# A change to a kernel

A Trainium2 kernel in raw Bass. Each change is traced through the code before it is run; then its result is given, and at the end why.

## The inputs

From the reference program:

~~~python
D_MODEL = 1024
BATCH = 1
SEQ = 512
DEPTH = 2
GRID_W = 64
CTX_LEN = 256
HEAD_DIM = 64
GROUP_W = D_MODEL // 4
N_HEADS = GROUP_W // HEAD_DIM
N_KV_HEADS = N_HEADS // 2
GQ = N_HEADS // N_KV_HEADS
KV_W = N_KV_HEADS * HEAD_DIM
IN_W = 5 * GROUP_W + 2 * (GROUP_W + 2 * KV_W)
SHORT_CONV = 3
CONF_CONV = 31
WINDOW = 128
Q_BLOCK = 128
N_EXPERTS = 16
EXPERT_FF = D_MODEL
CAPACITY_FACTOR = 2
ROPE_THETA = 10000.0
EPS = 1e-6
DEPTH_2 = 1
ROPE_THETA_2 = 500000.0
D_FF = 2816
MLA_HEADS = 8
MLA_Q_RANK = 256
MLA_KV_RANK = 128
MLA_NOPE = 64
MLA_ROPE = 32
MLA_V = 64
MLA_WIDTH = MLA_HEADS * MLA_V
DIFF_HEADS = 4
DIFF_HEAD_DIM = 64
DIFF_ROT = DIFF_HEAD_DIM // 4
DIFF_WIDTH = DIFF_HEADS * 2 * DIFF_HEAD_DIM
IN_SPLITS = (MLA_Q_RANK, MLA_KV_RANK, MLA_ROPE, DIFF_WIDTH, DIFF_WIDTH, DIFF_WIDTH, D_MODEL, D_MODEL)
IN_COLS = sum(IN_SPLITS)
_first_inputs = second_inputs
_narrow_inputs = second_inputs
_drawn_inputs = setup_inputs
def setup_inputs(seed=0):
    out = dict(first_inputs(seed))
    for name, value in second_inputs(seed + 1).items():
        if name != "x":
            out[name + "_2"] = value
    return out
def setup_inputs(seed=0):
    import zlib
    import numpy as np
    out = dict(_drawn_inputs(seed))
    spreads = {}
    factors = {'sink': 8.0,
     'q_norm_g': 8.0,
     'k_norm_g': 8.0,
     'diff_lam_q2_2': 7.208,
     'diff_lam_k2_2': 7.208}
    for name, (base, spread) in spreads.items():
        noise = np.random.default_rng([zlib.crc32(name.encode()), seed]).standard_normal(out[name].shape)
        drawn = base * np.exp(spread * noise) if base else spread * noise
        out[name] = __import__('jax').numpy.asarray(drawn.astype(out[name].dtype))
    for name, factor in factors.items():
        out[name] = (out[name] * factor).astype(out[name].dtype)
    return out
~~~

## The kernel

This version passes the check below. Parts that the changes do not touch are left out, as marked.

~~~python
import itertools
from contextlib import ExitStack
import numpy as np
import concourse.bass as bass
from concourse import mybir
F32 = mybir.dt.float32
U32 = mybir.dt.uint32
I32 = mybir.dt.int32
F32R = mybir.dt.float32r
BF16 = mybir.dt.bfloat16
ALU = mybir.AluOpType
ACT = mybir.ActivationFunctionType
AX = mybir.AxisListType
P = 128
D = 1024
KD = D // P
SEQ = 512
CTX = 256
ST = SEQ // P
CT = CTX // P
NTOK = SEQ + CTX
LAYERS = 2
HD = 64
HEADS = 4
# ... lines 25 to 34 left out
SLOTS = 4
SLOT = KD * 512
# ... lines 37 to 40 left out
F_CHUNKS = D_FF // P
# ... lines 42 to 46 left out
D_HEADS, D_ROT = 4, 16
# ... lines 48 to 58 left out
OUT_STEPS = (10, 8)
# ... lines 60 to 72 left out
    def __init__(self, name, layer=0, bank_uses=(), signals=None, units=(), repeat_units=0, **facts):
        self.name, self.layer, self.facts = name, layer, facts
        self.signals = dict(signals or {})
# ... lines 76 to 81 left out
        self.number = 0
    def at(self, signal, n):
        return self.base.get(signal, 0) + n
# ... lines 85 to 87 left out
    for number, stage in enumerate(stages):
        stage.number = number
# ... lines 90 to 92 left out
        stage.base = dict(total)
        stage.first_unit = unit
# ... lines 95 to 100 left out
        self.number, self.kind, self.g, self.main = number, kind, g, main
        self.queries = (0, SEQ) if main else (SEQ, NTOK)
        self.heads = 2 * g
# ... lines 104 to 108 left out
        self.number, self.group, self.qt, self.j = number, group, qt, j
# ... lines 110 to 112 left out
        self.number, self.group, self.kt = number, group, kt
# ... lines 114 to 119 left out
def attention_plan(layer):
    kinds = [(kind, g) for kind in (1, 0) for g in range(2)]
    order = [(kind, g, main) for kind, g in kinds for main in ((True, False) if layer == 0 else (True,))]
    groups, units, steps, events = [], 0, 0, 0
    last, taken = {}, {}
    ahead = 2 if layer == 0 else 1
    for number, (kind, g, main) in enumerate(order):
        group = Group(number, kind, g, main)
# ... lines 128 to 138 left out
        for kt in group.keys:
# ... lines 140 to 142 left out
            for j in (range(2) if main else [None]):
# ... lines 144 to 149 left out
    for group in groups:
        group.later = groups[group.number + ahead] if group.number + ahead < len(groups) else None
        sinks = sum(other.kind == 0 for other in groups[:group.number + ahead])
        early = group.main and group.later and not (group.later.kind == 0 and sinks >= 2)
        group.shift_step = len(group.steps) - 2 if early else len(group.steps) - 1 if group.later else None
# ... lines 155 to 157 left out
        group.rows_at = [sum(counts[:n]) for n in range(len(group.steps) + 1)]
# ... lines 159 to 162 left out
        self.eng, self.sem, self.n, self.turns = eng, sem, 0, 0
# ... lines 164 to 177 left out
def block_one_stages(a):
# ... lines 179 to 185 left out
    for l in range(LAYERS):
        tiles = ST + CT if l == 0 else ST
        all_tiles = ST + CT
        if l == 0:
            stages.append(Stage("ada", l, bank_uses=[2] * 6 + [0, 0],
                                signals=dict({f"tile_loaded{t}": 16 for t in range(all_tiles)}, mean_root=all_tiles, h_ready=all_tiles)))
        else:
            stages.append(Stage("join", l, bank_uses=[1] * BANKS,
                                signals=dict({f"tile_loaded{t}": 16 for t in range(all_tiles)}, mean_root=ST, h_ready=ST,
# ... lines 195 to 197 left out
        groups = n_chunks * parts
# ... lines 199 to 205 left out
        stages.append(Stage("conv_in", l, bank_uses=[(groups - b + banks - 1) // banks for b in range(banks)] + ([CT] * 2 if l else []),
                            units=units, parts=parts, banks=banks,
                            signals=dict(dict(tables_loaded=16 * 5, angles=1, sines=1, lam_sum=1, lam_exp=1, mean_root=CT, h_ready=CT,
# ... lines 209 to 212 left out
        stages.append(Stage(
            "qkv", l, bank_uses=[2 + (VALUES_LAST[l] < all_tiles), 0] * 3 + [all_tiles, all_tiles],
            signals=dict(head_sums=all_tiles, head_roots=all_tiles, qk_ready=all_tiles, x_again=0 if l else 16 * tiles), tiles=tiles,
            units=[(weight_unit(a["w_in"][l], (CONV_COLS + 512 * j, CONV_COLS + 512 * j + 512)), last_pair)
                   for j in range(2)]))
        groups, units, events = attention_plan(l)
# ... lines 219 to 225 stand in the diff
                         score_full=events, prob_ready=events,
                         prob_read=events - sum(len(group.steps[-1].parts) for group in groups if group.kind == 1), mixed=2 * len(groups), mixed_taken=4 * len(groups))))
        stages.append(Stage("conv_out", l, bank_uses=[0] * 6 + [2, 0],
                            signals=dict(centered=1, squared=2, normed=2, w_high=OUT_STEPS[l], w_split=OUT_STEPS[l])))
        stages.append(Stage(
            "w_out", l, tiles=tiles,
            signals=dict(rows_loaded=16 * 3 * (tiles // 2 - 1), projected=tiles, projected_taken=tiles, residual=tiles, out_root=tiles,
# ... lines 233 to 235 left out
        stages.append(Stage("route", l, bank_uses=[0, 1, 0, 1],
                            signals=dict(logits_taken=1, logit_exp=1, affinity=1, ranked=1, indexed=1), tiles=tiles))
        both = tiles > ST
        own = {name: EXPERTS for name in ("x_full", "x_done", "silu_x", "act_x", "act_done", "y_x")}
        if both:
            own.update({name: EXPERTS for name in ("c_full", "c_done", "silu_ctx", "act_c", "y_high", "y_c")})
        own.update({f"piece{i}": 16 * EXPERTS for i in range(8)})
        own.update({f"piece{i}": 8 * EXPERTS for i in range(8, PIECES)})
        own["gates_loaded"] = 64 if both else 32
        for half in range(2):
            own[f"gathered{half}"] = (3 if both else 2) * 8 * EXPERTS
        if both:
            own.update(scattered=2 * 16 * (EXPERTS - 1), y_free=EXPERTS + 1, spread_ready=1)
        else:
            own.update(spread_ready=EXPERTS, spread=ST * (EXPERTS - 1), spread_taken=ST * (EXPERTS - 1))
        stages.append(Stage("experts", l, repeat_units=SLOTS, tiles=tiles, both=both,
                            signals=dict(own, tokens_loaded=16,
                                         gu_read=4 * EXPERTS, d_read=4 * EXPERTS)))
    return stages
def block_two_stages(a):
# ... lines 256 to 262 left out
    def ffn(which):
        units = []
        for u in range((F_CHUNKS + 3) // 4):
            last = min(F_CHUNKS, 4 * u + 4) - 1
            for n, name in enumerate(("gate", "up")):
                reader = ("down_read", DOWN_AHEAD - 1) if last == F_CHUNKS - 1 and n == 0 else (2 * (last % 4) + n, last // 4)
                units.append((unit(a[f"ffn{which}_w_{name}_2"], (0, D), (512 * u, 128 * (last + 1))), reader))
        up = Stage("ffn_up", which, bank_uses=[len(range(b // 2, F_CHUNKS, 4)) for b in range(BANKS)],
                   signals=dict(w_high=2 * F_CHUNKS, w_split=2 * F_CHUNKS, gain_loaded=16), units=units)
# ... lines 272 to 276 left out
        down = Stage("ffn_down", which, bank_uses=[1] * BANKS, units=units,
                     signals=dict(down_read=F_CHUNKS - 1, w_high=F_CHUNKS, w_split=F_CHUNKS, residual=ST, out_root=ST, rows_ready=ST,
# ... lines 279 to 293 left out
    groups = 4 * L_HEADS // 2 + 4 * D_HEADS
    n_units = 2 * groups
    last_pair = (2 * (ST - 1), 0)
    return [
        Stage("join_two", signals=dict(spread=ST, h_taken=ST, mean_root=ST, x_normed=ST, out_root=ST, rows_ready=ST,
                                       turned_full=2 * ST, h_high=2 * ST)),
        *ffn(1),
        Stage("latent_in", bank_uses=[0, 0, 0, 0, ST // 2, ST // 2, ST // 2, ST // 2], signals=dict(latent_root=2 * ST, latent_sum=2 * ST, latent=ST),
              units=[(unit(w_in, (0, D), (0, LATENT)), (4 + (ST - 1) % 2, (ST - 1) // 2))]),
        Stage("latent_qk", bank_uses=[ST, 0, ST, 0, ST, ST, ST, ST], signals=dict(q_rows=ST, k_rows=ST),
              units=[(unit(a["mla_w_uq_2"], (0, Q_RANK), (0, L_HEADS * L_QK)), (0, ST - 1)),
                     (unit(a["mla_w_ukv_2"], (0, KV_RANK), (0, L_HEADS * (NOPE + L_V))), (2, ST - 1))]),
        Stage("attend_two", bank_uses=plan.uses,
              signals=dict(qk_rows=ST, neg_max=n_units, y_sum=4 * D_HEADS, y_root=ST, y_rows=groups),
              units=[(unit(w_in, (0, D), (LATENT + D_W * j, LATENT + D_W * j + D_W)), (0 if j < 2 else 2, ST - 1))
                     for j in range(3)]),
        Stage("merge", bank_uses=[KD // 2] * BANKS,
              signals=dict(gain_loaded=16, merged=KD, w_high=3 * KD, w_split=3 * KD, rows_high=2 * KD, rows_split=2 * KD), units=merge_units),
        Stage("project", bank_uses=[1, 0, 1, 0, 1, 0, 1, 0],
              signals=dict(residual=ST, out_root=ST, rows_ready=ST, turned_full=2 * ST, h_high=2 * ST),
# ... lines 314 to 320 left out
PROJECT_STEPS = 40
class PlanTwo:
    def __init__(self):
# ... lines 324 to 332 left out
        per = PROJECT_STEPS // ST
# ... lines 334 to 351 left out
    def projections(self, step):
        per = 3 * KD * ST
# ... lines 354 to 361 left out
def two_blocks_kernel(nc, a, out, stages):
    with ExitStack() as ctx:
# ... lines 364 to 369 left out
        sem = Semaphores()
# ... lines 371 to 408 left out
        def rounded(name, base, first, *shape):
            return nc.alloc_sbuf_tensor_at(name, [P, *shape], F32R, offset=base + 4 * first)
        low_slots = rounded("low_slots", slots_at, 0, SLOTS, KD, 512)
        at = [0]
# ... lines 413 to 436 left out
        tail_rows = arena[:, at[0] - 4 * D:at[0]].rearrange("p (a b) -> p a b", b=D)
# ... lines 438 to 462 left out
        q_twice = [rounded(f"q_twice{l}", slots_at, (unit + 1) % SLOTS * SLOT, 2, HEADS, SEQ)
                   for l, unit in enumerate(first_slots("qkv"))]
        q_twice_ctx = rounded("q_twice_ctx", X_at, ST * D, 2, HEADS, CTX)
# ... lines 466 to 486 left out
        at[0] = 2 * LEN_A + 2 * LEN_B
# ... lines 488 to 497 left out
        at[0] = at_probs
# ... lines 499 to 522 left out
        at[0] = 0
# ... lines 524 to 532 left out
        at[0] = at_y
# ... lines 534 to 539 left out
        at[0] = 0
# ... lines 541 to 552 left out
        at[0] = 0
# ... lines 554 to 586 left out
        def pe_may_fill(pe, stage, b, use):
            if isinstance(use, int) and stage.at(f"bank{b}", use) == 0:
                return
            pe.wait_ge(sem[f"free{b}"], stage.at(f"bank{b}", use))
# ... lines 591 to 602 left out
        def out_operands(st, n):
            k = OUT_SPLIT[0]
            if n < 2 or n >= 6:
                pair = n % 2
                lo, hi = ((0, 2 * P), None, None, (2 * P, SEQ), (SEQ, NTOK))[n // 2]
                ks = slice(k + 2 * pair, k + 2 * pair + 2)
# ... lines 609 to 611 left out
            ks = slice(k + 2 * pair, k + 2 * pair + 2)
# ... lines 613 to 615 left out
        ffnT_ahead = [rounded(f"ffnT_ahead{n}", slots_at, unit % SLOTS * SLOT + SLOT // 2, DOWN_AHEAD, SEQ)
                      for n, unit in enumerate(ahead_units)]
# ... lines 618 to 639 left out
        def landings(unit):
            return 16 * (unit // SLOTS + 1 - sum(first <= unit for first in held)
                         - sum(other <= unit and (unit - other) % SLOTS == 0 for other in hollow))
# ... lines 643 to 648 left out
        def in_last_group(st, c):
            g = (c + 1) * st.facts["parts"] - 1
            return g % st.facts["banks"], g // st.facts["banks"]
# ... lines 652 to 665 left out
        def enter(eng, stage):
            if stage.number:
                for other in ("scalar", "vector", "gpsimd"):
                    eng.wait_ge(sem[f"{other}_finished"], stage.number)
        def tile_cols(t):
            return slice(t * P, t * P + P)
        block = ctx.enter_context(nc.Block())
        @block.sync
        def _(sp):
            readers = []
            def load(unit, out_in):
                out_, in_ = out_in
                if unit >= SLOTS:
                    name, value = readers[unit - SLOTS]
                    sp.wait_ge(name, value)
                sp.dma_start(out_, in_).then_inc(sem[f"loaded{unit % SLOTS}"], 16)
            sp.wait_ge(sem["gpsimd_steps"], 1)
            sp.dma_start(silu_c[:, :, 0:2], a["c_pair"]).then_inc(sem["c_loaded"], 16)
            def load_ada(first, last):
                for n in range(first, last):
                    if n >= 4:
                        sp.wait_ge(sem["ada_read"], n - 3)
# ... lines 688 to 698 stand in the diff
                    unit = stage.first_unit + j
                    if make is not None:
                        load(unit, make(slot_of(unit)))
                    if unit + 1 < len(ADA_BEHIND):
                        load_ada(ADA_BEHIND[unit], ADA_BEHIND[unit + 1])
                    if isinstance(b, int):
                        readers.append((sem[f"full{b}"], at_bank(stage, b, use)))
                    else:
                        readers.append((sem[b], stage.at(b, use + 1)))
# ... lines 708 to 715 stand in the diff
                def load_piece(expert, i):
                    source = (a["w_gate"], a["w_up"])[i % 2][l] if i < 8 else a["w_down"][l]
                    q = i // 2 if i < 8 else i % 4
# ... lines 719 to 723 left out
                    sp.dma_start(piece_of(stage, i), rows).then_inc(sem[f"piece{i}"], 16)
                def load_gu(e, low):
                    for pair in range(4):
                        if low:
                            sp.wait_ge(sem["gu_read"], stage.at("gu_read", 4 * (low - 1) + pair + 1) + (0 if isinstance(e, int) else (e - low) * 4))
                        load_piece(e, 2 * pair)
                        load_piece(e, 2 * pair + 1)
                def load_down(e, low):
                    for q in range(4):
                        if low >= 2:
                            sp.wait_ge(sem["d_read"], stage.at("d_read", 4 * (low - 2) + q + 1) + (0 if isinstance(e, int) else (e - low) * 4))
                        load_piece(e, 8 + 4 * (low % 2) + q)
                for pair in range(4):
                    name, value = readers[first + pair - SLOTS]
                    sp.wait_ge(name, value)
# ... lines 739 to 741 left out
                sp.wait_ge(sem["vector_finished"], stage.facts["arena_free"])
                load_down(1, 1)
                sp.wait_ge(sem["logits"], projected.at("logits", 1))
                sp.wait_ge(sem["scalar_finished"], stage.facts["arena_free"])
                if l == 0:
                    sp.wait_ge(sem["sums_begun"], projected.at("sums_begun", projected.signals["sums_begun"]))
                else:
                    sp.wait_ge(sem["rows_stored"], projected.at("rows_stored", projected.signals["rows_stored"]))
                load_down(0, 0)
                load_gu(1, 1)
                with sp.Fori(0, EXPERT_PAIRS) as pair:
# ... lines 753 to 758 left out
                for pair in range(4):
                    readers.append((sem["gu_read"], stage.at("gu_read", 4 * (EXPERTS - 1) + pair + 1)))
        @block.tensor
        def _(pe):
            def product(out_, pairs, signal=None):
                for n, (lhsT, rhs) in enumerate(pairs):
# ... lines 765 to 785 left out
            def ada(st):
                def turn_tile(i):
# ... lines 788 to 790 left out
                    for half in range(2):
                        b = 2 * (i % 3) + half
                        pe_may_fill(pe, st, b, i // 3)
                        for c in range(4):
                            mm = pe.transpose(bank[:, b, tile_cols(c)], tail_rows[:, i % 4, tile_cols(4 * half + c)], ident[:, :])
# ... lines 796 to 853 left out
            def join_two(st):
# ... lines 855 to 860 left out
                for n in range(2):
                    pe.wait_ge(sem["w_split"], up.at("w_split", n + 1))
                    up_columns(up, 0, n, slice(0, last * P), None)
# ... lines 864 to 868 left out
            def conv_in(st):
                banks = st.facts["banks"]
                parts = st.facts["parts"]
                for c in range(IN_CHUNKS):
# ... lines 873 to 875 left out
                    for part in range(parts):
# ... lines 877 to 880 left out
                        for k in range(KD):
                            if c == 0:
                                pe.wait_ge(sem[f"in_low{k % 2}"], st.at(f"in_low{k % 2}", KD // 2 * part + k // 2 + 1))
                            for m, (w, x) in enumerate(((high, in_hT_high[st.layer]), (high, in_hT_low), (low, in_hT_high[st.layer]))):
# ... lines 885 to 924 left out
            def attend(st):
                groups = st.facts["groups"]
                def mains_to(group):
                    return sum(other.main for other in groups[:group.number + 1])
                def row_scores(unit):
                    group, qt = unit.group, unit.qt
                    b = unit.pair
# ... lines 932 to 941 stand in the diff
                        if before:
                            pe.wait_ge(sem["sink_row"], st.at("sink_row", before))
                    kT = k_both[:, group.kind, group.g, :]
                    if not group.main:
                        for j in range(2):
                            mm = pe.matmul(bank[:, b, CTX * j:CTX * j + CTX],
                                           q_twice_ctx[:, group.kind, group.heads + j, tile_cols(qt - ST)],
# ... lines 949 to 951 left out
                    q = q_twice[st.layer][:, group.kind, group.heads + unit.j, tile_cols(qt)]
# ... lines 953 to 955 left out
                    else:
                        for n, t in enumerate(local):
# ... lines 958 to 972 left out
                def scores(one):
                    group = one.group
                    if one.first:
                        pe.wait_ge(sem["shift_done"], st.at("shift_done", group.number + 1))
                        if group.main:
                            pe.wait_ge(sem["rows_split"], st.at("rows_split", mains_to(group)))
# ... lines 979 to 981 left out
                    for j, b, event, previous in one.parts:
                        if previous is not None:
                            pe.wait_ge(sem["prob_ready"], st.at("prob_ready", previous + 1))
                        if j is None:
                            out_ = bank[:, b, :].rearrange("p (a n) -> p a n", a=2)
                            pe.matmul(out_, both, q_twice_ctx[:, group.kind, group.heads:group.heads + 2, :], start=True, stop=False)
                            pe.matmul(out_, high, rest[:, group.heads:group.heads + 2, SEQ:NTOK],
# ... lines 989 to 993 left out
                        pe.matmul(bank[:, b, 0:one.hi - one.lo], both, q_twice[st.layer][:, group.kind, group.heads + j, one.lo:one.hi],
                                  start=True, stop=False)
                        mm = pe.matmul(bank[:, b, 0:one.hi - one.lo], high, rest[:, group.heads + j, one.lo:one.hi],
# ... lines 997 to 1001 left out
                def mix(one):
# ... lines 1003 to 1006 left out
                    for j in range(2):
                        b, event = one.parts[j if group.main else 0][1:3]
                        if j == 0 or group.main:
# ... lines 1010 to 1012 left out
                        p = probT[:, b, 0:hi - lo] if group.main else probT[:, b, CTX * j:CTX * j + CTX]
# ... lines 1014 to 1018 left out
                        elif group.main or j:
                            mm.then_inc(sem["prob_read"], 1)
                    if group.kind == 0 and one.last:
                        pe.wait_ge(sem["sink_row"], st.at("sink_row", 2 * sum(other.kind == 0 for other in groups[:group.number + 1])))
# ... lines 1023 to 1137 left out
            def experts(st):
# ... lines 1139 to 1226 left out
                per = 48 if both else 32
# ... lines 1228 to 1257 left out
            def ffn_up(st):
                for c in range(F_CHUNKS):
                    b = 2 * (c % 4)
                    for n in range(2):
# ... lines 1262 to 1265 left out
                        up_columns(st, c, n, slice(0, SEQ), sem[f"full{b + n}"])
# ... lines 1267 to 1475 left out
        def _(act):
# ... lines 1477 to 1495 left out
            def ada(st):
                def take(i):
                    b = 2 * (i % 3)
                    act.wait_ge(sem[f"full{b}"], at_bank(st, b, i // 3))
                    act.activation(HT[:, 0:4, tile_cols(i)], bank[:, b, :].rearrange("p (k n) -> p k n", k=4),
                                   ACT.Copy).then_inc(sem[f"free{b}"], 1)
# ... lines 1502 to 1507 left out
                own = stage_behind(st)
                for c in range(IN_RING[0]):
                    high_columns(own, c)
                for n in range(2 * KD):
                    k, (lo, hi) = in_part(n)
                    act.wait_ge(sem["in_modulated"], own.at("in_modulated", n + 1))
                    act.activation(in_hT_high[0][:, k, lo:hi], HT[:, k, lo:hi], ACT.Copy).then_inc(sem["in_high"], 1)
            def join(st):
                own = stage_behind(st)
# ... lines 1517 to 1521 left out
                for k in range(KD):
                    act.wait_ge(sem[f"free{k}"], at_bank(st, k, 0))
                    act.activation(in_hT_high[1][:, k, 0:SEQ], HT[:, k, 0:SEQ], ACT.Copy).then_inc(sem["in_high"], 1)
# ... lines 1525 to 1534 left out
            def take_high(st, i, banks):
                for half in range(2):
                    act.wait_ge(sem["turned_full"], st.at("turned_full", 2 * i + half + 1))
                    act.activation(hT_high[:, 4 * half:4 * half + 4, tile_cols(i)],
                                   bank[:, banks[half], :].rearrange("p (k n) -> p k n", k=4), ACT.Copy).then_inc(sem["h_high"], 1)
# ... lines 1540 to 1551 left out
            def conv_in(st):
                banks = st.facts["banks"]
                parts = st.facts["parts"]
                for c in range(CONV_COLS // P):
# ... lines 1556 to 1560 left out
                    for part in range(parts if what in (0, 1, 4) else 0):
# ... lines 1562 to 1566 left out
                        dst, func = {0: (conv_a_gate[:, half, lo:hi], ACT.Copy),
                                     1: (conv_a_in[:, half, start:start + hi - lo], ACT.Copy),
# ... lines 1569 to 1574 left out
            def qkv(st):
                def take_values(i):
                    b = 2 * (i % 3)
                    for kind in range(2):
                        ins = act.activation(V_ext[:, i, kind, HD:5 * HD].rearrange("p (g n) -> p g n", g=2)[:, :, 0:HD],
                                             bank[:, b + kind, 384:512].rearrange("p (g n) -> p g n", g=2), ACT.Copy)
                    return ins
                def take_turned(i):
                    keys_only = st.layer == 1 and i >= ST
                    q_ext = Q_ext(st.layer)
                    for kind in range(2):
# ... lines 1586 to 1588 left out
                        for g in range(2):
                            rows = slice(HD * g, HD * g + HD)
                            if not keys_only:
                                act.activation(q_ext[0:HD, kind, 2 * g:2 * g + 2, tile_cols(i)], turned[rows, 0:2, :], ACT.Copy)
                            ins = act.activation(K_ext[0:HD, kind, g, tile_cols(i)], turned[rows, 2, :], ACT.Copy)
                        ins.then_inc(sem[f"free{b}"], 1)
                if st.layer == 0:
                    act.activation(mask_ident[:, :], ident[:, :], ACT.Copy)
                    act.activation(mask_band[:, :, :], band[:, :, :], ACT.Copy)
                for i in range(ST + CT):
# ... lines 1599 to 1604 left out
                    ins = act.activation(z[:, :, lo:384], bank[:, b:b + 2, lo:384], ACT.Copy)
# ... lines 1606 to 1618 left out
            def attend(st):
                groups = st.facts["groups"]
                q_ext = Q_ext(st.layer)
                def take_shift(group):
                    n = group.queries[1] - group.queries[0]
                    act.wait_ge(sem["shift_full"], st.at("shift_full", group.number + 1))
                    if group.kind == 0:
# ... lines 1626 to 1629 left out
                        for j in range(2):
                            act.activation(rows[HD:HD + 1, j, 0:n], bank[0:1, 4 + j, 0:n], ACT.Exp, scale=HD ** -0.5,
                                           bias=sink[0:1, st.layer, group.heads + j:group.heads + j + 1]).then_inc(sem["sink_row"], 1)
                    act.activation(q_low[st.layer][HD:HD + 1, group.kind, group.heads:group.heads + 2, group.queries[0]:group.queries[1]],
                                   bank[0:1, 4:6, 0:n], ACT.Copy).then_inc(sem["shift_done"], 1)
                def round_operands(group):
                    kind, g = group.kind, group.g
                    heads = q_ext[0:HD, kind, 2 * g:2 * g + 2, :]
                    q = q_twice[st.layer][:, kind, 2 * g:2 * g + 2, :]
# ... lines 1639 to 1648 stand in the diff
                    if group.number:
                        act.wait_ge(sem["total_read"], st.at("total_read", group.number))
                    for j in range(2):
                        y, sums = slice(HD * j, HD * j + HD), slice(HD * (1 - j), HD * (1 - j) + HD)
                        act.wait_ge(sem["mixed"], st.at("mixed", 2 * group.number + 1 + j))
                        act.activation(total[y, 0:n], bank[sums, 6 + j, 0:n], ACT.Copy).then_inc(sem["mixed_taken"], 1)
                        act.activation(HT[y, 4 + 2 * group.kind + group.g, cols], bank[y, 6 + j, 0:n], ACT.Copy)                           .then_inc(sem["mixed_taken"], 1)
                def make_taps():
                    made = 0
                    for part, (lo, hi) in enumerate([(0, SEQ)] + ([(SEQ, NTOK)] if st.layer == 0 else [])):
                        for k in range(TAPS_B):
# ... lines 1660 to 1662 left out
                            act.activation(products[:, made % 4, 0:hi - lo], conv_b_in[:, 0, at_k:at_k + hi - lo], ACT.Copy,
# ... lines 1664 to 1666 left out
                def exponentials(one):
                    for j, b, event, previous in one.parts:
                        act.wait_ge(sem["score_full"], st.at("score_full", event + 1))
                        wait_read(previous)
                        n = one.hi - one.lo if one.group.main else SEQ
# ... lines 1672 to 1674 left out
                for group in groups:
                    for one in group.steps:
                        for j, b, event, previous in one.parts:
                            if one.last and group.kind == 1:
                                mixed += 1 if group.main else 2
# ... lines 1680 to 1692 left out
                to_round = [group for group in groups if group.main]
# ... lines 1694 to 1699 left out
                for group in groups:
                    for n, one in enumerate(group.steps):
# ... lines 1702 to 1709 left out
                        if done > 8:
                            for _ in one.parts:
                                next(ready_taps, None)
                            if st.layer == 0 and n % 2 and group.main:
# ... lines 1714 to 1717 left out
            def conv_out(st):
                n = NTOK if st.layer == 0 else SEQ
                out_stage = stage_behind(st)
                def out_high(step_of):
# ... lines 1722 to 1725 left out
                    act.activation(high, whole, ACT.Copy).then_inc(sem["w_high"], 1)
# ... lines 1727 to 1763 left out
            def experts(st):
                both = st.facts["both"]
                def take(e):
                    act.wait_ge(sem["c_full"], st.at("c_full", 1) + e)
                    act.activation(xT_c, bank[:, 1, 0:256], ACT.Copy).then_inc(sem["c_done"], 1)
# ... lines 1769 to 1777 left out
                def outcome(e):
# ... lines 1779 to 1781 left out
                    act.activation(y_high[0:64, :], bank[64:P, 6, :], ACT.Copy).then_inc(sem["y_high"], 1)
# ... lines 1783 to 1899 left out
            def split_merge(st, c, m):
# ... lines 1901 to 1908 left out
                act.activation(merge_high[turn % 4][:, :, :], w[:, :, tile_cols(c % 4)], ACT.Copy).then_inc(sem["w_high"], 1)
            def attend_two(st):
# ... lines 1911 to 1929 left out
                def take_values(i):
                    act.wait_ge(sem["full2"], at_bank(st, 2, i))
                    act.activation(v_diff[:, i, :], bank[:, 2, :], ACT.Copy).then_inc(sem["free2"], 1)
# ... lines 1933 to 1940 left out
                def take_turned(what, i, use):
                    act.wait_ge(sem["full3"], at_bank(st, 3, use))
                    if what == "y":
                        kind, qt, h, _ = units[2 * i]
                        chunk = h // 2 if kind == 0 else 4 + h
                        act.activation(yT[:, chunk, tile_cols(qt)], bank[:, 3, 0:P], ACT.Copy).then_inc(sem["free3"], 1)
# ... lines 1947 to 1968 left out
            def merge(st):
                def rows(source, x):
                    for k in range(KD):
                        act.activation(mergeT_high[source][:, k, :], x[:, k, 0:SEQ], ACT.Copy).then_inc(sem["rows_high"], 1)
# ... lines 1973 to 1991 left out
            for st in stages:
# ... lines 1993 to 2000 left out
                act.activation(done_mark[:, 0:1], eps[:, :], ACT.Copy).then_inc(sem["scalar_finished"], 1)
        @block.vector
        def _(dve):
# ... lines 2004 to 2052 left out
            def ada(st):
# ... lines 2054 to 2058 left out
                for i in range(ST + CT):
# ... lines 2060 to 2063 left out
                    scaled(tail_rows[:, i % 4, :], i, i).then_inc(sem["h_ready"], 1)
# ... lines 2065 to 2067 left out
                own = stage_behind(st)
# ... lines 2069 to 2086 left out
            def join(st):
                own = stage_behind(st)
# ... lines 2089 to 2178 left out
            def qkv(st):
# ... lines 2180 to 2182 left out
                for i in range(ST + CT):
# ... lines 2184 to 2188 left out
                    heads = z[:, 1, h0 * HD:].rearrange("p (h d) -> p h d", d=HD)
                    sq = squares[:, h0 * HD:].rearrange("p (h d) -> p h d", d=HD)
                    dve.wait_ge(sem[f"free{b}"], at_bank(st, b, use))
                    step(dve.tensor_tensor(sq, heads, heads, ALU.mult))
# ... lines 2193 to 2195 left out
                    step(dve.tensor_tensor(heads, heads, per_row(small[:, 16 + h0:22], nh, HD), ALU.mult))
                    step(dve.tensor_tensor(heads, heads, head_gain[:, l, h0:6, :], ALU.mult))
# ... lines 2198 to 2212 left out
                    for kind in range(2):
                        c0 = 384 * kind
                        pieces = [(slice(c0 + 256, c0 + 384), None)]
                        if not keys_only:
                            pieces.append((slice(c0, c0 + 256), "q"))
# ... lines 2218 to 2229 left out
            def attend(st):
                l = st.layer
                groups = st.facts["groups"]
                def maximum(unit):
# ... lines 2234 to 2239 left out
                    if group.main:
# ... lines 2241 to 2251 left out
                    for j in range(2):
                        v, out_ = small[:, raw + j * n:raw + j * n + n], neg_max[:, raw + j * n:raw + j * n + n]
                        if group.kind == 0:
                            h = group.heads + j
                            ins = dve.scalar_tensor_tensor(out_, v, raw_sink[:, h:h + 1], minus_ones[:, 0:n], ALU.max, ALU.mult)
                        else:
                            ins = dve.scalar_tensor_tensor(out_, v, 1.0, minus_ones[:, 0:n], ALU.mult, ALU.mult)
# ... lines 2259 to 2265 stand in the diff
                def taps(chunk, part):
                    lo, hi = (0, SEQ) if part == 0 else (SEQ, NTOK)
                    start = part * (SEQ + 2 * PAD_B)
# ... lines 2269 to 2280 left out
                def outcome(group):
                    n = group.queries[1] - group.queries[0]
                    cols = slice(*group.queries)
# ... lines 2284 to 2289 left out
                for group in groups[:ahead]:
                    if group.main:
# ... lines 2292 to 2294 left out
                for group in groups:
                    units = groups[group.number + ahead].units if group.number + ahead < len(groups) else []
                    if units and units[0].group.main:
# ... lines 2298 to 2330 left out
            def w_out(st):
                tiles, ring = st.facts["tiles"], h_ring.shape[1]
                dve.wait_ge(sem["rows_loaded"], st.at("rows_loaded", st.signals["rows_loaded"]))
# ... lines 2334 to 2356 left out
            def route(st):
# ... lines 2358 to 2378 left out
                for r in range(rounds):
                    ranked = slice(0, lanes if 8 * r < CAP_C else HALF_LANE + EXPERTS)
                    cols, values = slice(8 * r, 8 * r + 8), affT[ranked, :]
# ... lines 2382 to 2385 left out
                first, second, context = slice(0, EXPERTS), slice(HALF_LANE, HALF_LANE + EXPERTS), slice(C_LANE, C_LANE + EXPERTS)
# ... lines 2387 to 2423 left out
            def experts(st):
                both = st.facts["both"]
# ... lines 2426 to 2444 left out
                def outcome(e, half):
                    step.later(dve.tensor_copy(now[:, half:half + 1], gate_of_x[:, bass.ds(e, 1)]))
                    if both:
                        step.later(dve.tensor_copy(now[0:64, 2 + half:3 + half], gate_of_c[0:64, bass.ds(e, 1)]))
                    else:
                        step.later(dve.tensor_copy(now[:, 12 + half:13 + half], token_of_x[:, bass.ds(e, 1)]))
                    step.wait_for(0)
                    if isinstance(e, int) and e == 0:
                        dve.wait_ge(sem["gates_loaded"], st.at("gates_loaded", st.signals["gates_loaded"]))
                        dve.wait_ge(sem["tokens_loaded"], st.at("tokens_loaded", 16))
                    if not both:
                        dve.tensor_scalar(marks[half], token_ids[1], now[:, 12 + half:13 + half], None, ALU.is_equal).then_inc(sem["spread_ready"], 1)
                    dve.wait_ge(sem["d_read"], st.at("d_read", 4) + e * 4)
                    if both:
                        dve.wait_ge(sem["y_free"], st.at("y_free", 1) + e)
                    dve.scalar_tensor_tensor(y_x[:, half, :], bank[:, 5, :], now[:, half:half + 1], moe_gate_x, ALU.mult, ALU.mult)\
# ... lines 2461 to 2564 left out
            def ffn_down(st):
                for k in range(DOWN_AHEAD, F_CHUNKS):
                    split_down(st, k)
                for t in range(ST + 1):
# ... lines 2569 to 2577 left out
                    if t:
# ... lines 2579 to 2581 left out
                        row_norm(tail_rows[:, t - 1, :], t - 1, gain_row[:, :]).then_inc(sem["rows_ready"], 1)
# ... lines 2583 to 2634 left out
            def attend_two(st):
# ... lines 2636 to 2639 left out
                def rows_of_qk(i):
                    heads = qk_diff.rearrange("p (h d) -> p h d", d=HD)
# ... lines 2642 to 2730 left out
            def project(st):
                dve.wait_ge(sem["gain_loaded"], 32)
                for i in range(ST):
# ... lines 2734 to 2738 left out
                    row_norm(tail_rows[:, i, :], i, gain_row[:, :]).then_inc(sem["rows_ready"], 1)
# ... lines 2740 to 2758 left out
        def _(pool):
# ... lines 2760 to 2780 left out
            def ada(st):
# ... lines 2782 to 2786 left out
                for dst, src in constants:
                    pool.dma_start(dst[tuple([slice(None)] * len(dst.shape))], src).then_inc(sem["constants"], 16)
# ... lines 2789 to 2818 left out
                pool.wait_ge(sem["tables_loaded"], st.at("tables_loaded", 16 * 5))
            def attend(st):
                l = st.layer
                parts = [(0, SEQ)] + ([(SEQ, NTOK)] if l == 0 else [])
# ... lines 2823 to 2829 stand in the diff
                        ins = pool.tensor_tensor(rest[:, :, SEQ:NTOK], whole[:, :, SEQ:NTOK], q_twice_ctx[0:HD, kind, heads, :].bitcast(F32),
                                                 ALU.subtract)
                    ins.then_inc(sem["rows_split"], 1)
                query_rest(0)
                for part, (lo, hi) in enumerate(parts):
# ... lines 2835 to 2852 left out
                for part, (lo, hi) in enumerate(parts):
# ... lines 2854 to 2873 left out
            def conv_out(st):
                for t in range(ST, ST + CT if st.layer == 0 else ST):
                    pool.dma_start(X[:, t, :], residual_rows(t)).then_inc(sem["x_again"], 16)
                for row in range(2 if st.layer == 0 else 1):
                    for n, comp in enumerate((2, 4, 3)):
                        pool.dma_start(out_mods[:, 3 * row + n, :], mods_rows[st.layer][row, comp * D:comp * D + D].partition_broadcast(P))\
                            .then_inc(sem["rows_loaded"], 16)
            def w_out(st):
                tiles, ring = st.facts["tiles"], h_ring.shape[1]
# ... lines 2883 to 2892 left out
            def experts(st):
                both = st.facts["both"]
                tail = now.bitcast(U32)
                tokens = st.facts["tiles"] * P
# ... lines 2897 to 2907 left out
                    step(pool.tensor_copy(tail[:, n:n + kinds], index[:, first:first + kinds, bass.ds(e, 1)].rearrange("p a b -> p (a b)")))
                for half in range(2):
                    gather([index[:, n, half:half + 1] for n in range(kinds)], half)
                for row, gate in ((0, moe_gate_x), (1, moe_gate_c)) if both else ((0, moe_gate_x),):
                    n = 64 if row == 0 else 32
                    for h in range(2):
                        pool.dma_start(gate[n * h:n * h + n, :], mods_rows[st.layer][row, 5 * D + 512 * h:5 * D + 512 * h + 512].partition_broadcast(n))\
                            .then_inc(sem["gates_loaded"], 16)
                if st.layer:
                    for n, name in enumerate(("final_g", "ffn1_norm_2")):
                        pool.dma_start(join_gains[:, n, :], a[name].partition_broadcast(P)).then_inc(sem["join_gains"], 16)
                pool.dma_start(token_ids[st.layer], a["token_ids"]).then_inc(sem["tokens_loaded"], 16)
                step.wait_for(0)
                if both:
                    pool.tensor_copy(done_mark[:, 2:3], eps[:, :]).then_inc(sem["y_free"], 2)
# ... lines 2923 to 3045 left out
~~~

## The check

Each version is built for the chip and then run in the instruction-level simulator with its race detector on. The run must end, and the outputs must be finite and agree with the reference within bounds. A version can fail by a data race, a semaphore race, a deadlock, NaN or inf, wrong values, a read of memory that it has not written, or a refusal by the build. The simulator fills memory that was never written with NaN and refuses most reads of bytes that still belong to an earlier tile.

## Change 1, to the kernel above

~~~diff
--- before.py
+++ after.py
@@ -219,7 +219,8 @@
         stages.append(Stage(
             "attend", l, groups=groups,
             signals=dict(rowmax_full=units, rowmax_free=units, neg_max=len(groups), shift_full=len(groups), shift_done=len(groups),
-                         sink_row=2 * sum(group.kind == 0 for group in groups), rounded=(4 if l == 0 else 3) * sum(group.main for group in groups),
+                         sink_row=2 * sum(group.kind == 0 for group in groups), rounded=(3 if l == 0 else 2) * sum(group.main for group in groups),
+                         copied_by_sp=(32 if l == 0 else 16) * sum(group.main for group in groups),
                          rows_high=sum(group.main for group in groups),
                          rows_split=sum(group.main for group in groups),
                          tap_made=TAPS_B * (2 if l == 0 else 1), tap_added=TAPS_B * (2 if l == 0 else 1), total_read=len(groups),
@@ -688,11 +689,25 @@
                     l, third, k = n // (THIRDS * KD), n // KD % THIRDS, n % KD
                     sp.dma_start(ada_pieces[:, n % 4, :], a["ada_w"][l][P * k:P * k + P, 2 * D * third:2 * D * third + 2 * D])\
                         .then_inc(sem[f"ada_piece{n % 4}"], 16)
+            def double_queries(st):
+                per = 3 if st.layer == 0 else 2
+                for number, group in enumerate([group for group in st.facts["groups"] if group.main]):
+                    heads = slice(group.heads, group.heads + 2)
+                    q, q_ctx = q_twice[st.layer][:, group.kind, heads, :], q_twice_ctx[:, group.kind, heads, :]
+                    sp.wait_ge(sem["rounded"], st.at("rounded", per * number + 2))
+                    if number:
+                        sp.wait_ge(sem["copied_by_sp"], st.at("copied_by_sp", (32 if st.layer == 0 else 16) * number))
+                    sp.dma_start(q[HD:P].bitcast(F32), q[0:HD].bitcast(F32)).then_inc(sem["copied_by_sp"], 16)
+                    if st.layer == 0:
+                        sp.wait_ge(sem["rounded"], st.at("rounded", per * number + 3))
+                        sp.wait_ge(sem["copied_by_sp"], st.at("copied_by_sp", 32 * number + 16))
+                        sp.dma_start(q_ctx[HD:P].bitcast(F32), q_ctx[0:HD].bitcast(F32)).then_inc(sem["copied_by_sp"], 16)
             for stage in stages:
                 if stage.name == "ada":
                     load_ada(0, KD)
                 if stage.name == "attend":
                     attended = stage.at("mixed", stage.signals["mixed"])
+                    double_queries(stage)
                 if stage.name == "w_out":
                     sp.wait_ge(sem["mixed"], attended)
                 for j, (make, (b, use)) in enumerate(stage.units):
@@ -708,8 +723,8 @@
                 if stage.name == "ffn_down" and stage.layer == 2:
                     for t in range(ST):
                         sp.wait_ge(sem["rows_ready"], stage.at("rows_ready", t + 1))
-                        sp.dma_start(out[t * P:(t + 1) * P, :], tail_rows[:, t, :]).then_inc(sem["stored"], 16)
-                    sp.wait_ge(sem["stored"], 16 * ST)
+                        sp.dma_start(out[t * P:(t + 1) * P, :], tail_rows[:, t, :]).then_inc(sem["copied_by_sp"], 16)
+                    sp.wait_ge(sem["copied_by_sp"], stage.at("copied_by_sp", 16 * ST))
                 if stage.name != "experts":
                     continue
                 l, first = stage.layer, stage.first_unit
@@ -932,10 +947,10 @@
                     if unit.previous is not None:
                         pe.wait_ge(sem["rowmax_free"], st.at("rowmax_free", unit.previous + 1))
                     if unit is group.units[0] and group.main:
-                        pe.wait_ge(sem["rounded"], st.at("rounded", (4 if st.layer == 0 else 3) * (mains_to(group) - 1) + 3))
+                        pe.wait_ge(sem["copied_by_sp"], st.at("copied_by_sp", (32 if st.layer == 0 else 16) * (mains_to(group) - 1) + 16))
                         pe.wait_ge(sem["rows_high"], st.at("rows_high", mains_to(group)))
                     if unit is group.units[0] and not group.main:
-                        pe.wait_ge(sem["rounded"], st.at("rounded", 4 * mains_to(group)))
+                        pe.wait_ge(sem["copied_by_sp"], st.at("copied_by_sp", 32 * mains_to(group)))
                     if unit is group.units[0] and group.number >= ahead:
                         pe.wait_ge(sem["shift_done"], st.at("shift_done", group.number))
                         before = 2 * sum(other.kind == 0 for other in groups[:group.number])
@@ -1639,10 +1654,8 @@
                     q_ctx = q_twice_ctx[:, kind, 2 * g:2 * g + 2, :]
                     act.activation(k_high[st.layer][0:HD + 1, kind, g, :], K_ext[0:HD + 1, kind, g, :], ACT.Copy).then_inc(sem["rounded"], 1)
                     act.activation(q[0:HD], heads[:, :, 0:SEQ], ACT.Copy).then_inc(sem["rounded"], 1)
-                    act.activation(q[HD:P], heads[:, :, 0:SEQ], ACT.Copy).then_inc(sem["rounded"], 1)
                     if st.layer == 0:
-                        act.activation(q_ctx[0:HD], heads[:, :, SEQ:NTOK], ACT.Copy)
-                        act.activation(q_ctx[HD:P], heads[:, :, SEQ:NTOK], ACT.Copy).then_inc(sem["rounded"], 1)
+                        act.activation(q_ctx[0:HD], heads[:, :, SEQ:NTOK], ACT.Copy).then_inc(sem["rounded"], 1)
                 def take_outcome(group):
                     n = group.queries[1] - group.queries[0]
                     cols = slice(*group.queries)
@@ -2259,7 +2272,7 @@
                     ins.then_inc(sem["neg_max"], 1)
                 def stack_keys(group):
                     mains = sum(other.main for other in groups[:group.number + 1])
-                    dve.wait_ge(sem["rounded"], st.at("rounded", (4 if l == 0 else 3) * (mains - 1) + 1))
+                    dve.wait_ge(sem["rounded"], st.at("rounded", (3 if l == 0 else 2) * (mains - 1) + 1))
                     keys, high, both = [v[:, group.kind, group.g, :] for v in (K_ext, k_high[l], k_both)]
                     step(dve.tensor_tensor(both[HD:P], keys[0:HD], high[0:HD].bitcast(F32), ALU.subtract))
                     dve.tensor_copy(both[0:HD], high[0:HD].bitcast(F32)).then_inc(sem["rows_high"], 1)
@@ -2823,7 +2836,7 @@
                 mains = [group for group in st.facts["groups"] if group.main]
                 def query_rest(number):
                     kind, heads = mains[number].kind, slice(mains[number].heads, mains[number].heads + 2)
-                    pool.wait_ge(sem["rounded"], st.at("rounded", (4 if l == 0 else 3) * (number + 1)))
+                    pool.wait_ge(sem["rounded"], st.at("rounded", (3 if l == 0 else 2) * (number + 1)))
                     rest, whole = q_low[l][0:HD, kind, heads, :], Q_ext(l)[0:HD, kind, heads, :]
                     ins = pool.tensor_tensor(rest[:, :, 0:SEQ], whole[:, :, 0:SEQ], q_twice[l][0:HD, kind, heads, :].bitcast(F32), ALU.subtract)
                     if l == 0:
~~~

### Trace

**Step 1. The diff by hunk.**
- Plan: `rounded` per main group falls from 4/3 to 3/2, and a new signal `copied_by_sp` gets 32/16 per main group.
- SP: `double_queries` copies `q_twice` and, in layer 0, `q_twice_ctx` from partitions 0:64 to 64:128. It is called at stage `attend`.
- Output stores: semaphore `stored` becomes `copied_by_sp`.
- PE `row_scores`: waits on `rounded` become waits on `copied_by_sp`.
- ACT `round_operands`: the two upper-half copies go, and the lower context copy takes the increment.
- DVE `stack_keys` and Pool `query_rest`: `rounded` factors become 3/2.

**Step 2. Counts of `rounded`.** ACT per main group in layer 0: `k_high` +1, `q[0:HD]` +1, `q_ctx[0:HD]` +1, so 3. Layer 1 has the first two, so 2. `order` gives four mains in each layer: totals 12 and 8, as the signal says. DVE waits for 3(m-1)+1: 1, 4, 7, 10, always the key copy. In layer 1 it is base 12 plus 1, 3, 5, 7, also the key copy. Pool waits for 3, 6, 9, 12 and then base plus 2, 4, 6, 8, the last copy of each group. In layer 0 the increment now sits on the `q_ctx[0:HD]` copy that Pool reads, and `q[0:HD]` has its own earlier increment. The counts fit.

**Step 3. Counts of `copied_by_sp`.** Layer 0, number 0: SP waits `rounded` 2, copies q (to 16), waits `rounded` 3 and `copied_by_sp` 16, copies q_ctx (to 32). Number 1: waits `rounded` 5 and `copied_by_sp` 32, copies to 48, then waits 6 and 48, copies to 64. Number 3: waits 11 and 96, to 112, then 12 and 112, to 128. Layer 1 has base 128: waits `rounded` 12+2, copies to 144; the last waits 12+8 and 128+48, then copies to 192. The signal totals 128 and 64 match.

**Step 4. Can a partial completion satisfy a PE wait?** The Trainium skill's DMA page warns that two DMAs in flight on one semaphore can fill each other's count. Here SP waits for the full previous count before each next copy. The first copy of layer 1 has no such wait; is layer 0's last copy complete by then? PE's last context group, with `mains_to` = 4, waits 32*4 = 128 before its scores. ACT takes the resulting `mixed`, and much later increments layer 1's `rounded`, which SP waits for. Only one copy is ever in flight.

**Step 5. PE waits.** Main m waits 32(m-1)+16 in layer 0: 16, 48, 80, 112, exactly the query copy of that group. Context group waits are 32, 64, 96, 128, exactly its context copy. In layer 1 the waits are 128+16, +32, +48, +64. The dropped `rounded` wait also covered `q[0:HD]`; SP waited for `rounded` +2 before issuing the copy, so the ordering reaches PE through it. The key operand still has `rows_high`. `scores` reads the same `q_twice` slices later on the same engine, after its group's `row_scores`.

**Step 6. Does the DMA address the right bytes?** `q_twice` is [128, 2, 4, 512]. `q_twice[st.layer][:, group.kind, heads, :]` is [128, 2, 512] and `q[HD:P]` slices dim 0, so both sides are [64, 2, 512]. The context sides are [64, 2, 256]. `group.heads` is `2 * g`, the same pair ACT rounds. Partitions are stepped only by dim 0, source and destination do not overlap, and the runs are few and contiguous. The upper bytes are read by PE only after this write, so no NaN fill is read.

**Step 7. Dtype on the SP queue.** A float32r destination would count as a cast, which is SWDGE only on the skill's DMA page. Both sides carry `.bitcast(F32)`, so it is a plain float32 copy and legal on SP. The copied bits are those ACT rounded into float32r. Could the build demand that a float32r matmul operand be written by an instruction with a float32r output? The Trainium skill does not say, and no printed line settles it; this stays open as a risk.

**Step 8. Older owners of the destination bytes.** `q_twice` lies in slot (unit+1)%SLOTS and `q_twice_ctx` in X's context rows. ACT formerly wrote the upper halves right after the lower ones, under the same waits. The DMA starts after the lower copy's increment, so it inherits those waits. Later overwriters: Pool's `pool.dma_start(X[:, t, :], ...)` in `conv_out` follows attend's finish, which follows `mixed`, which follows PE's wait for the context copy. Later weight loads into the slots follow `sp.wait_ge(sem["mixed"], attended)`. Both are closed.

**Step 9. Does SP now block something?** `double_queries` stalls SP until the last main group is rounded. Any loads it could delay are those between attend and the `w_out` wait on `mixed`. Printed `conv_out` has no units, and the printed part of attend's Stage shows none. The qkv loads were issued in the previous pass of the loop. ACT's rounding order `to_round` is groups in order, the order SP waits in. ACT lines 1680 to 1709 are partly left out, but any PE progress they need for group k requires copies only of earlier groups, which SP has already been able to issue. No cycle shows.

**Step 10. Stores.** At `ffn_down` layer 2 the base is 192. Four stores raise it to 256, and the wait asks for 192+64, the full count, so no partial sum passes. The doubling copies are all complete, since PE waited for 192. `stored` has no remaining printed use.

**Step 11. Weighing.** The riskiest new access is the SP write to `q[HD:P]` read by PE; PE's `copied_by_sp` wait at 32(m-1)+16, with SP's own serial wait, closes it. The remaining doubt is a build check on float32r producers. The forecast is that the version passes.

Verdict before the run: it passes the check (chance of passing: 76 in 100).

### Result

The version passed the check. It also gave the right result on a Trainium2 chip.

## Why change 1 passed

A near version failed with a semaphore race:

~~~text
SemaphoreRace: PE (I-1952) waits for semaphore $115 on_chip_copies >= 64, which can be met by SP (I-202) (incremented it to 64) and also by SP (I-202) (incremented it to 64), SP (I-204) (incremented it to 80), SP (I-207) (incremented it to 96), SP (I-209) (incremented it to 112), SP (I-212) (incremented it to 128): on hardware the wait may pass after either.
~~~

From that version to this one (the hunks that bear on the fault; 5 others are left out):

~~~diff
--- before.py
+++ after.py
@@ -696,9 +696,11 @@
                     q, q_ctx = q_twice[st.layer][:, group.kind, heads, :], q_twice_ctx[:, group.kind, heads, :]
                     sp.wait_ge(sem["rounded"], st.at("rounded", per * number + 2))
-                    sp.dma_start(q[HD:P].bitcast(F32), q[0:HD].bitcast(F32)).then_inc(sem["on_chip_copies"], 16)
+                    if number:
+                        sp.wait_ge(sem["copied_by_sp"], st.at("copied_by_sp", (32 if st.layer == 0 else 16) * number))
+                    sp.dma_start(q[HD:P].bitcast(F32), q[0:HD].bitcast(F32)).then_inc(sem["copied_by_sp"], 16)
                     if st.layer == 0:
                         sp.wait_ge(sem["rounded"], st.at("rounded", per * number + 3))
-                        sp.wait_ge(sem["on_chip_copies"], st.at("on_chip_copies", 32 * number + 16))
-                        sp.dma_start(q_ctx[HD:P].bitcast(F32), q_ctx[0:HD].bitcast(F32)).then_inc(sem["on_chip_copies"], 16)
+                        sp.wait_ge(sem["copied_by_sp"], st.at("copied_by_sp", 32 * number + 16))
+                        sp.dma_start(q_ctx[HD:P].bitcast(F32), q_ctx[0:HD].bitcast(F32)).then_inc(sem["copied_by_sp"], 16)
             for stage in stages:
                 if stage.name == "ada":
@@ -946,8 +948,8 @@
                         pe.wait_ge(sem["rowmax_free"], st.at("rowmax_free", unit.previous + 1))
                     if unit is group.units[0] and group.main:
-                        pe.wait_ge(sem["on_chip_copies"], st.at("on_chip_copies", (32 if st.layer == 0 else 16) * (mains_to(group) - 1) + 16))
+                        pe.wait_ge(sem["copied_by_sp"], st.at("copied_by_sp", (32 if st.layer == 0 else 16) * (mains_to(group) - 1) + 16))
                         pe.wait_ge(sem["rows_high"], st.at("rows_high", mains_to(group)))
                     if unit is group.units[0] and not group.main:
-                        pe.wait_ge(sem["on_chip_copies"], st.at("on_chip_copies", 32 * mains_to(group)))
+                        pe.wait_ge(sem["copied_by_sp"], st.at("copied_by_sp", 32 * mains_to(group)))
                     if unit is group.units[0] and group.number >= ahead:
                         pe.wait_ge(sem["shift_done"], st.at("shift_done", group.number))
~~~

The weak point is one semaphore counting four main groups of SP copies. The Trainium skill's DMA page states the rule: a copy's 16 increments come from engines that finish independently, so two copies in flight on one semaphore can fill each other's count.

The line that keeps it right is `if number: sp.wait_ge(sem["copied_by_sp"], ... (32 if st.layer == 0 else 16) * number)`, before each group's `q` copy. With the wait of `32 * number + 16` before the context copy, each later copy within a layer starts only at the full previous count. Layer 1's first copy follows through PE's wait for 128 and `mixed`.

The near version lacks that line. Its message has a PE wait for 64, the `32 * mains_to(group)` wait of the second context group. I-202 brings the count to 64 and is likely group 1's context copy. I-204, to 80, is likely group 2's `q` copy, gated only by `rounded`. Both could be in flight, so 64 could be reached before the context copy had all landed. In the passing version group 2's copy waits for 32*2 = 64 first. Stale upper query rows on a chip from the near version: not run.

The trace in hindsight. The forecast was right. Step 4 decided it, with step 3's counts: it asked whether a partial completion could satisfy PE's wait, and closed it with SP's full-count waits and, between layers, the 128 wait and `mixed`. Recounted, 32, 64, 96, 128 and then 144 to 192 hold, as does 192 + 64 = 256 for the stores. Step 7's open doubt, whether the build wants a float32r producer behind the bitcast copy, is settled: the build accepted it, and the chip gave the right result. Step 9's deadlock argument rested partly on left-out ACT lines and step 8's on the left-out stage entry of Pool; the result agrees with both.

To carry over. When several DMA copies share one semaphore and a consumer waits for an intermediate count, check that each copy the wait does not count is issued only after that wait or after the full count it waits for, across loop trips as well as within a trip.
